# A change to a kernel

A Trainium2 kernel in Tile. Each change is traced through the code before it is run; then its result is given, and at the end why.

## The inputs

From the reference program:

~~~python
D_MODEL = 1024
BATCH = 1
SEQ = 512
DEPTH = 1
HEAD_DIM = 64
ROPE_THETA = 10000.0
NORM_EPS = 1e-6
NEG_INF = -1e30
DIFF_HEADS = 4
DIFF_V_DIM = 2 * HEAD_DIM
DIFF_WIDTH = DIFF_HEADS * DIFF_V_DIM
Q_BLOCK = 128
NSA_HEADS = 8
NSA_KV_GROUPS = 2
NSA_HEADS_PER_GROUP = NSA_HEADS // NSA_KV_GROUPS
NSA_WIDTH = NSA_HEADS * HEAD_DIM
KV_COLS = NSA_KV_GROUPS * HEAD_DIM
CMP_BLOCK = 32
CMP_STRIDE = 16
CMP_HIDDEN = 4 * HEAD_DIM
SLC_BLOCK = 64
SLC_TOPK = 16
WINDOW = 512
NSA_Q_BLOCK = 64
N_BRANCHES = 3
MIX_WIDTH = DIFF_WIDTH + NSA_WIDTH
IN_COLS = 2 * DIFF_HEADS * 2 * HEAD_DIM + DIFF_WIDTH + NSA_WIDTH + 6 * KV_COLS + NSA_HEADS * N_BRANCHES
D_FF = ((8 * D_MODEL + 3 * 256 - 1) // (3 * 256)) * 256
DEPTH_2 = 2
N_EVEN = (DEPTH_2 + 1) // 2
N_ODD = DEPTH_2 // 2
D_CONV_A = D_MODEL // 2
N_FOX_HEADS = (D_MODEL // 2) // HEAD_DIM
D_FOX = N_FOX_HEADS * HEAD_DIM
SHORT_CONV_WIDTH = 3
CONFORMER_CONV_WIDTH = 31
BLOCK_Q = 128
_FF_RAW = -(-8 * D_MODEL // 3)
OFF_GB = 0
def setup_inputs(seed=0):
    out = dict(first_inputs(seed))
    for name, value in second_inputs(seed + 1).items():
        if name != "x":
            out[name + "_2"] = value
    return out
def setup_inputs(seed=0):
    import zlib
    import numpy as np
    out = dict(_drawn_inputs(seed))
    spreads = {}
    factors = {'lambda_q2': 8.0,
     'k_cmp_pos': 8.0,
     'b_pw1_2': 5.798,
     'b_dw_2': 3.237,
     'ln_b_2': 6.635,
     'b_pw2_2': 3.814}
    for name, (base, spread) in spreads.items():
        noise = np.random.default_rng([zlib.crc32(name.encode()), seed]).standard_normal(out[name].shape)
        drawn = base * np.exp(spread * noise) if base else spread * noise
        out[name] = jnp.asarray(drawn.astype(out[name].dtype))
    for name, factor in factors.items():
        out[name] = (out[name] * factor).astype(out[name].dtype)
    return out
~~~

## The kernel

This version passes the check below. Parts that the changes do not touch are left out, as marked.

~~~python
from contextlib import ExitStack
from itertools import chain
import numpy as np
import concourse.bass as bass
import concourse.tile as tile
from concourse import mybir
from concourse._compat import with_exitstack
F32 = mybir.dt.float32
F32R = mybir.dt.float32r
BF16 = mybir.dt.bfloat16
AF = mybir.ActivationFunctionType
ALU = mybir.AluOpType
AX = mybir.AxisListType.X
MUL, ADD, SUB = ALU.mult, ALU.add, ALU.subtract
P = 128
S = 512
D = 1024
KC = D // P
# ... lines 19 to 21 left out
EPS = 1e-6
LN_EPS = 1e-5
NEG = -1e30
NC = 31
# ... lines 26 to 61 left out
for _n, _w in (("causal", 128), ("tri", 128), ("bm", 4), ("rowok", 16), ("cmpmask", 512),
               ("cos", 512), ("sin", 512)):
# ... lines 64 to 72 stand in the diff
@with_exitstack
# ... lines 74 to 79 stand in the diff
    whp = ctx.enter_context(tc.tile_pool(name="wh", bufs=3))
    tmpp = ctx.enter_context(tc.tile_pool(name="tmp", bufs=7))
    smp = ctx.enter_context(tc.tile_pool(name="sm", bufs=8))
    statp = ctx.enter_context(tc.tile_pool(name="stat", bufs=2))
    accp = ctx.enter_context(tc.tile_pool(name="accp", bufs=1))
    dramp = ctx.enter_context(tc.tile_pool(name="dram", bufs=1, space=bass.MemoryType.DRAM))
    psum = ctx.enter_context(tc.tile_pool(name="psb", bufs=6, space=bass.MemoryType.PSUM))
    psum_s = ctx.enter_context(tc.tile_pool(name="pss", bufs=2, space=bass.MemoryType.PSUM))
    def blk(dt=F32):
        return blkp.tile([P, 4, S], dt, name="B", tag="B")
    def tmp(dt=F32):
        return tmpp.tile([P, S], dt, name="t", tag="t")
    def small(n=16):
        return smp.tile([P, n], F32, name="sm", tag="sm%d" % n)
    def bank(tag="b"):
        return psum.tile([P, S], F32, name=tag, tag="b")
    def sbank():
        return psum_s.tile([P, S], F32, name="s", tag="s")
    FULL = slice(0, S)
# ... lines 99 to 102 left out
    ident = constp.tile([P, P], F32, name="ident")
# ... lines 104 to 108 left out
    mhalf = constp.tile([P, 4], F32, name="mhalf")
    nc.gpsimd.memset(mhalf, -0.5)
    maskn = constp.tile([P, P], BF16, name="maskn")
# ... lines 112 to 118 left out
    def wload(key, n=1024, lo=None, pool=None):
        raw = rawp.tile([P, 1024], F32, name="raw", tag="raw")
# ... lines 121 to 124 left out
        hi = pool.tile([P, 1024], F32R, name="whi", tag="whi")
# ... lines 126 to 135 left out
    class Act:
        def __init__(self, nch=8):
            self.h = [blk(F32R) for _ in range((nch + 3) // 4)]
            self.l = [blk(F32R) for _ in range((nch + 3) // 4)]
        def hi(self, c, ts=FULL):
            return self.h[c // 4][:, c % 4, ts]
        def lo(self, c, ts=FULL):
            return self.l[c // 4][:, c % 4, ts]
        def put(self, c, src, scale=None, ts=FULL):
            hi, lo = self.hi(c, ts), self.lo(c, ts)
            if scale is None:
                nc.scalar.activation(hi, src, AF.Copy)
                nc.vector.tensor_tensor(lo, src, hi.bitcast(F32), op=SUB)
            else:
                nc.scalar.activation(hi, src, AF.Copy, scale=scale)
                nc.vector.scalar_tensor_tensor(lo, src, scale, hi.bitcast(F32), op0=MUL, op1=SUB)
    def unit_mm(ps, w, act, k0, nk, woff=0, start=True, stop=True, ts=FULL):
# ... lines 153 to 158 stand in the diff
            self.ps = None
        def step(self, act, k, ts):
            if self.ps is None:
# ... lines 162 to 166 left out
        def __init__(self):
            self.acc = accp.tile([P, S], F32, name="acc", tag="acc")
            self.n = {}
            self.extra = [[], []]
        def add(self, src, ts=FULL, last=False):
# ... lines 172 to 187 left out
    def colsum(srcs, tiles=range(4)):
        ps = sbank()
        for i in tiles:
            for k, s in enumerate(srcs):
                nc.tensor.matmul(ps[:, i:i + 1], s[:, i * P:(i + 1) * P], ones[:, 0:1],
                                 start=k == 0, stop=k == len(srcs) - 1)
        return ps
    def bcast(src, tiles=range(4)):
        ps = sbank()
        for i in tiles:
            nc.tensor.transpose(ps[:, i * P:(i + 1) * P], src[:, i:i + 1].to_broadcast([P, P]), ident)
        return ps
    class Rstd:
        def __init__(self, stat):
            self.stat = stat
            self.rc = statp.tile([P, 4], F32, name="rc", tag="rc")
            self.R = statp.tile([P, S], F32, name="R", tag="R")
        def one(self, h):
            t = slice(2 * h, 2 * h + 2)
            ps = colsum([self.stat.acc] + self.stat.extra[h], range(2 * h, 2 * h + 2))
            ms = small(4)
            nc.vector.tensor_scalar(ms[:, t], ps[:, t], 1.0 / D, EPS, op0=MUL, op1=ADD)
            nc.gpsimd.tensor_tensor(self.rc[:, t], ms[:, t], mhalf[:, t], op=ALU.pow)
# ... lines 211 to 222 stand in the diff
        st = Stat() if gpre else None
        rs = Rstd(fst)
# ... lines 225 to 239 left out
        tail = list(tail)
# ... lines 241 to 265 left out
    def out_first(key, kh, act, f, lo=None):
        for mp in range(4):
            w = wload((key, kh, mp), lo=lo)
# ... lines 269 to 277 stand in the diff
        for mp in range(4):
            w = wload((key, kh, mp), pool=whp)
            for mi in range(2):
                m = mp * 2 + mi
                def unit(ts, m=m, mi=mi, w=w):
                    ps = bank("mm")
                    fm = f[m // 4][:, m % 4, ts]
                    unit_mm(ps[:, ts], w, act, 0, 4, woff=mi * 512, ts=ts)
                    nc.vector.tensor_tensor(fm, ps[:, ts], fm, op=ADD)
                    fst.add(fm, ts, last=m == 7)
# ... lines 288 to 293 left out
    def diag_jobs(pool):
# ... lines 295 to 298 left out
        for c in range(KC):
            for i in range(2):
                for q in range(0, NPE[c], 4):
                    n = min(4, NPE[c] - q)
                    t = tmp()
                    nc.gpsimd.tensor_tensor(
                        t[:, :n * P].rearrange("p (k m) -> p k m", k=n), ident.unsqueeze(1).to_broadcast([P, n, P]),
                        wsp[:, i, c * TAPS + q:c * TAPS + q + n].bitcast(F32).unsqueeze(2).to_broadcast([P, n, P]),
                        op=MUL)
# ... lines 308 to 330 stand in the diff
                nc.vector.tensor_tensor(a, pg, R, op=MUL)
                nc.scalar.activation(a, a, AF.Silu)
# ... lines 333 to 338 stand in the diff
                w = wload(("fd", l, t, m), nj * P, pool=whp if t == 2 and m >= 5 else None)
                def down(ts, m=m, w=w, hid=hid, nj=nj, t=t):
                    ps = bank("mm")
# ... lines 342 to 355 left out
        def __init__(self, pool, i):
            self.h = pool.tile([P, 1408], F32R, name="pth%d" % i)
            self.l = pool.tile([P, 1408], F32R, name="ptl%d" % i)
            for t in (self.h, self.l):
                nc.gpsimd.memset(t[:, 0:P].bitcast(F32), 0.0)
# ... lines 361 to 372 left out
        def av(self, out, passes, start, stop):
            n = 0
            for kb, off, w, q0 in self.AV:
                for lhs, which in passes:
                    rhs = (self.h if which == "h" else self.l)[:, off:off + w]
                    nc.tensor.matmul(out[:, q0:], lhs(kb), rhs, start=start and n == 0,
                                     stop=stop and n == 4 * len(passes) - 1)
                    n += 1
# ... lines 381 to 383 left out
        ps = sbank()
# ... lines 385 to 389 left out
    def rows(ppool):
        p = ppool.tile([P, 1280], F32, name="p", tag="p")
        return [p[:, o:o + n] for o, n in ((0, 128), (128, 256), (384, 384), (768, 512))]
    def softmax_rows(ppool, q, k1, k2):
        nm, sm = small(4), small(4)
        ps_ = rows(ppool)
        for i in range(4):
            s, n = scores(q, k1, k2, i, maskn)
            nc.vector.tensor_reduce(nm[:, i:i + 1], s[:, :n], axis=AX, op=ALU.max, negate=True)
            nc.scalar.activation(ps_[i], s[:, :n], AF.Exp, bias=nm[:, i:i + 1], accum_out=sm[:, i:i + 1])
        return ps_, sm
    def fold_halves(av, dst):
# ... lines 402 to 411 stand in the diff
    with ExitStack() as es:
        l1 = es.enter_context(tc.tile_pool(name="l1", bufs=1))
        xs0 = [blk() for i in range(2)]
# ... lines 415 to 429 left out
        st = Stat()
        start = Start((), ())
        start.w = [w0, w1]
        for c in range(KC):
# ... lines 434 to 436 left out
            start.step(act, c, FULL)
        wq = [wload(("in1", "nq0" + n)) for n in "AB"]
        nc.sync.dma_start(out=cols, in_=cols_d)
# ... lines 440 to 450 stand in the diff
            o, n = CONST[name]
            return con[:, o:o + n]
# ... lines 453 to 458 left out
        def proj(key, lo=None):
            w = wload(key, lo=lo)
# ... lines 461 to 468 stand in the diff
            nc.vector.tensor_tensor(t2, B, sR, op=MUL)
            nc.vector.tensor_tensor(t4, B, cR, op=MUL)
            nc.gpsimd.tensor_tensor(t1, t1, t2, op=SUB)
            nc.gpsimd.tensor_tensor(t3, t3, t4, op=ADD)
            sc = 0.125 if q else 1.0
# ... lines 474 to 493 stand in the diff
        nlam = l1.tile([P, 1], F32, name="nlam")
        sub8 = l1.tile([P, 1], F32, name="sub8")
        ptp = es.enter_context(tc.tile_pool(name="pt1", bufs=1))
        pp = es.enter_context(tc.tile_pool(name="p1", bufs=2))
        PTs = [PT(ptp, i) for i in range(NPT1)]
        npt = [0]
        def next_pt():
# ... lines 501 to 507 stand in the diff
        z = tmp()[:, 0:96].rearrange("p (i c) -> p i c", i=4)
        for i in range(4):
            ps = bank("mm")
            token_mm(ps[:, 0:280], act, i, wv, 3, 280)
            src = ps[:, 0:256].rearrange("p (s e) -> p s e", s=4)
# ... lines 513 to 516 left out
        nc.scalar.activation(z, z, AF.Exp, scale=-1.0)
        nc.vector.tensor_scalar(z, z, 1.0, None, op0=ADD)
        nc.vector.reciprocal(gates, z)
        cpp = ExitStack()
# ... lines 521 to 531 left out
        nc.vector.tensor_tensor(vr, pv, R, op=MUL)
        X2b = blk()
        X2 = [[X2b[:, 2 * s + g, :] for g in range(2)] for s in range(2)]
        for g in range(2):
            for sh in range(2):
                n = S - sh
                o = 64 * sh
                for h in range(2):
                    nc.sync.dma_start(out=X2[0][g][o + 32 * h:o + 32 * h + 32, 0:n],
                                      in_=kr[64 * h + 32 * g:64 * h + 32 * g + 32, sh:S])
# ... lines 542 to 548 stand in the diff
        nc.vector.tensor_tensor(lp[:, 0:64], lams[:, 0:64], lams[:, 64:128], op=MUL)
        nc.vector.tensor_tensor(lp[:, 64:128], lams[:, 128:192], lams[:, 192:256], op=MUL)
        nc.vector.tensor_reduce(lam2[:, 0:2], lp[:, 0:128].rearrange("p (a b) -> p a b", a=2), axis=AX, op=ADD)
# ... lines 552 to 558 left out
        def compress(s):
# ... lines 560 to 567 left out
            for w4 in range(4):
                raw = rawp.tile([P, 1024], F32, name="raw", tag="raw")
                nc.sync.dma_start(out=raw, in_=wts[UNITS[("cw1", s, w4)]])
                for j in range(4):
# ... lines 572 to 584 stand in the diff
            hT = cp.tile([P, 2, 62], F32, name="hT%d" % s)
            nc.scalar.activation(hT, pt[:, 0:128].rearrange("p (k n) -> p k n", k=2)[:, :, 0:62], AF.Copy)
            yield
# ... lines 588 to 622 left out
        def cmp_softmax(g):
# ... lines 624 to 651 left out
            yield
            pb = bank("mm")
            for i in range(4):
# ... lines 655 to 797 stand in the diff
    wpools.append(wxp)
    def reload_x(src):
        xs = [blk() for _ in range(2)]
# ... lines 801 to 806 left out
    start, act, st = out_second("wo1", 0, mixd, f, xs, "attn_post", "ffn_pre", ffn_keys(0), starts)
    with tc.tile_pool(name="wsp", bufs=1) as wsp:
        start, act, st = ffn(0, xs, start, act, st, "ffn_post", "mix_pre0",
                             [("in2", n, c) for c in range(2) for n in ("q", "k")], starts, wsp)
    with ExitStack() as es:
        xd = dramp.tile([D, S], F32, name="xd")
        for i in range(2):
            nc.sync.dma_start(out=xd[i * 512:(i + 1) * 512, :].rearrange("(c p) t -> p c t", p=P), in_=xs[i])
# ... lines 815 to 833 stand in the diff
                                               Vv[:, i, :, 0:64].bitcast(F32), op0=MUL, op1=SUB)
# ... lines 835 to 841 stand in the diff
            H, L = tmp(F32R), tmp(F32R)
            nc.scalar.activation(H, t, AF.Copy, scale=sc)
            nc.vector.scalar_tensor_tensor(L, t, sc, H.bitcast(F32), op0=MUL, op1=SUB)
            for a in range(2):
                r = slice(64 * a, 64 * a + 64)
                for dst, (u, v) in zip(dsts, ((H, L), (L, H))):
# ... lines 848 to 857 stand in the diff
        nc.vector.tensor_tensor(az, az, fz, op=ALU.max)
        nc.scalar.activation(az, az, AF.Exp, scale=-1.0)
        nc.scalar.activation(az, az, AF.Ln, bias=ones[:, 0:1])
# ... lines 861 to 868 left out
        cc = l2.tile([P, 4, 8], F32, name="cc")
        ncc = l2.tile([P, 4, 8], F32, name="ncc")
        nc.vector.tensor_copy(cc, pc[:, 0:32].rearrange("p (i h) -> p i h", i=4))
        nc.vector.tensor_scalar(ncc, pc[:, 0:32].rearrange("p (i h) -> p i h", i=4), -1.0, None, op0=MUL)
# ... lines 873 to 902 stand in the diff
            if c == 0:
                mixa.append(Act(4))
            mixa[0].put(c, y)
# ... lines 906 to 959 stand in the diff
                         [(n, c) for c in range(2) for n in ("p1a", "p1g")], starts)
# ... lines 961 to 967 stand in the diff
        s1 = l3.tile([P, S], F32, name="s1")
        mu0 = l3.tile([P, S], F32, name="mu0")
        sqs = Stat()
        def shifted(c):
# ... lines 972 to 988 stand in the diff
            nc.gpsimd.memset(up[:, 0:PAD], 0.0)
            zg, ta = tmp(), tmp()
# ... lines 991 to 1042 left out
        pa = colsum([s1])
        pb = colsum([sqs.acc])
        mud, ms = small(4), small(4)
# ... lines 1046 to 1049 left out
        nc.vector.tensor_tensor(ms, ms, m2, op=SUB)
        rs = small(4)
        nc.gpsimd.tensor_tensor(rs, ms, mhalf, op=ALU.pow)
# ... lines 1053 to 1066 left out
        tail = []
# ... lines 1068 to 1082 left out
    start, act, st = transition(tail, fst, f, xs, "mix_post1", "ffn_pre1", ffn_keys(2), starts)
# ... lines 1084 to 1089 left out
    def put(key, w):
        out[UNITS[key], :, :w.shape[1]] = w
# ... lines 1092 to 1108 left out
    for cc in range(2):
# ... lines 1110 to 1115 left out
    for key, Wo in (("wo1", a["w_out"][0]), ("wo2", a["w_out_2"][0])):
# ... lines 1117 to 1129 left out
        for t, (j0, nj) in enumerate(THIRDS):
# ... lines 1131 to 1149 left out
    def put(name, w):
        o, n = COLS[name]
        out[:, o:o + n] = w
# ... lines 1153 to 1172 left out
    def put(name, w):
        o, n = CONST[name]
        out[:, o:o + n] = w
# ... lines 1176 to 1208 left out
~~~

## The check

Each version is built for the chip and then run in the instruction-level simulator with its race detector on. The run must end, and the outputs must be finite and agree with the reference within bounds. A version can fail by a data race, a semaphore race, a deadlock, NaN or inf, wrong values, a read of memory that it has not written, or a refusal by the build. The simulator fills memory that was never written with NaN and refuses most reads of bytes that still belong to an earlier tile. Tile gives a tile its slot at its first write; tiles of one tag take their slots in the order in which the code first writes them, while other ready work may be reordered; a deadlock over slots is found when the kernel is built. The race detector takes semaphore waits and drains, with what follows from them, as order. Queue order serves between TensorE's matmuls and transposes, except in the row-tile case below; on another engine it does not order a compute instruction's write after an earlier compute instruction's read, whatever the distance. It also counts as data races, when nothing orders them, two engines on one PSUM bank and 32-partition quadrant, reads included; two matmuls from different row tiles of one tiling mode into one bank and quadrant; and two Pool instructions in which different Q7 cores both read or both write the same 16 partitions, the cores being counted from each operand's start partition. A wait on an engine's compute instruction covers its earlier compute instructions. Most reads of SBUF or PSUM bytes last written under another tensor's name are refused, padding included.

## Change 1, to the kernel above

~~~diff
--- before.py
+++ after.py
@@ -64,9 +64,8 @@
     CONST[_n] = (sum(w for _, w in CONST.values()), _w)
 NCONST = sum(w for _, w in CONST.values())
 NPT1 = 1
-FILL = {2: 1, 3: 1, 5: 1, 6: 1, 7: 1, 9: 1, 11: 1, 13: 1, 15: 1}
-FFILL = ((0, 1), (1, 1), (1, 1), (1, 1), (1, 1), (1, 1), (1, 1), (1, 1))
-DFILL = ((1, 1), (1, 1), (2, 1), (1, 1))
+L1_WANT = (0.7,) * 16 + (1.3,)
+L2_WANT = (2.8,)
 NPE = (8,) * 8
 NPOOL = 9
 NDIAG = max(NPE)
@@ -74,6 +73,7 @@
 def kernel_body(ctx: ExitStack, tc: tile.TileContext, xT, cols_d, const_d, cw2_d, wts, outT):
     nc = tc.nc
     from concourse.masks import make_identity
+    ctx.enter_context(tc.manual_schedule(engines={mybir.EngineType.PE}))
     constp = ctx.enter_context(tc.tile_pool(name="const", bufs=1))
     blkp = ctx.enter_context(tc.tile_pool(name="blk", bufs=12))
     rawp = ctx.enter_context(tc.tile_pool(name="raw", bufs=3))
@@ -153,6 +153,38 @@
         hi, lo = w
         mm3(ps, [(hi[:, woff + j * P:woff + (j + 1) * P], lo[:, woff + j * P:woff + (j + 1) * P],
                   act.hi(k0 + j, ts), act.lo(k0 + j, ts)) for j in range(nk)], start, stop)
+    def unit_gen(ps, w, act, nk=KC, k0=0, woff=0, step=1):
+        for j in range(0, nk, step):
+            n = min(step, nk - j)
+            unit_mm(ps, w, act, k0 + j, n, woff + j * P, j == 0, j + n == nk)
+            yield 0.65 * n
+    def token_gen(ps, act, i, wv, step, n):
+        for k in range(0, KC, 2):
+            token_mm(ps, act, i, wv, step, n, (k, k + 1))
+            yield 0.65 * n / 256
+    def run(gen):
+        for _ in gen:
+            pass
+    class Weave:
+        def __init__(self, fill):
+            self.fill = fill
+            self.credit = 0.0
+            self.over = False
+        def want(self, t):
+            self.credit += t
+            while self.credit > 0 and not self.over:
+                c = next(self.fill, None)
+                if c is None:
+                    self.over = True
+                else:
+                    self.credit -= c
+        def until(self, cond):
+            while not cond() and not self.over:
+                c = next(self.fill, None)
+                if c is None:
+                    self.over = True
+                else:
+                    self.credit -= c
     class Start:
         def __init__(self, keys, pools):
             self.w = [wload(k, pool=p) for k, p in zip(keys, pools)]
@@ -211,12 +243,16 @@
         def two(self, h):
             pr = bcast(self.rc, range(2 * h, 2 * h + 2))
             nc.scalar.activation(self.R[:, HALF[h]], pr[:, HALF[h]], AF.Copy)
-        def whole(self):
-            for h in range(2):
-                self.one(h)
-            for h in range(2):
-                self.two(h)
-            return self.rc, self.R
+        def within(self, gen, n1, n2):
+            n = 0
+            for _ in gen:
+                n += 1
+                if n == n1:
+                    self.one(0)
+                    self.one(1)
+                if n == n2:
+                    self.two(0)
+                    self.two(1)
     def transition(tail, fst, f, xs, gpost, gpre, start_keys, start_pools):
         start = Start(start_keys, start_pools) if gpre else None
         act = Act() if gpre else None
@@ -269,9 +305,8 @@
             for mi in range(2):
                 m = mp * 2 + mi
                 ps = bank("mm")
-                unit_mm(ps, w, act, 0, 4, woff=mi * 512)
+                yield from unit_gen(ps, w, act, 4, 0, mi * 512)
                 nc.scalar.activation(f[m // 4][:, m % 4, :], ps, AF.Copy)
-            yield
     def out_second(key, kh, act, f, xs, gpost, gpre, start_keys, start_pools):
         fst = Stat()
         tail = []
@@ -308,23 +343,28 @@
                     nc.sync.dma_start(out=dscr[c, i, :, q * P:(q + n) * P], in_=t[:, :n * P])
                     yield
     def ffn(l, xs, start, act, st, gpost, gpre, start_keys, start_pools, extra=None):
-        _, R = Rstd(st).whole()
+        rs = Rstd(st)
+        R = rs.R
         f = [blk() for _ in range(2)]
         fst = None
         tail = []
         jobs = diag_jobs(extra) if extra else iter(())
-        def unit(key):
-            w = wload(key)
-            ps = bank("mm")
-            unit_mm(ps, w, act, 0, KC)
-            return ps
+        def pair(j):
+            res = []
+            for n in ("fg", "fu"):
+                w = wload((n, l, j))
+                ps = bank("mm")
+                yield from unit_gen(ps, w, act, step=2)
+                res.append(ps)
+            pairs[j] = res
+        pairs = {j: start.ps[2 * j:2 * j + 2] for j in range(2)}
+        rs.within(pair(2), 2, 4)
         for t, (j0, nj) in enumerate(THIRDS):
             hid = Act(nj)
             for j in range(j0, j0 + nj):
-                if j < 2:
-                    pg, pu = start.ps[2 * j], start.ps[2 * j + 1]
-                else:
-                    pg, pu = unit(("fg", l, j)), unit(("fu", l, j))
+                if j not in pairs:
+                    run(pair(j))
+                pg, pu = pairs.pop(j)
                 for _ in range(3):
                     next(jobs, None)
                 a, b = tmp(), tmp()
@@ -333,6 +373,8 @@
                 nc.vector.tensor_tensor(b, pu, R, op=MUL)
                 nc.gpsimd.tensor_tensor(a, a, b, op=MUL)
                 hid.put(j - j0, a)
+            if t < 2:
+                run(pair(j0 + nj))
             if t == 2:
                 fst = Stat()
             for m in range(KC):
@@ -402,10 +444,35 @@
         t = tmp()
         nc.scalar.activation(t[0:64], av[64:128], AF.Copy)
         nc.vector.tensor_tensor(dst, av[0:64], t[0:64], op=ADD)
-    def token_mm(ps, act, i, wv, step, n):
+    def token_mm(ps, act, i, wv, step, n, ks=range(KC)):
         mm3(ps, [(act.hi(k)[:, i * P:(i + 1) * P], act.lo(k)[:, i * P:(i + 1) * P],
                   wv[k // step][0][:, (k % step) * n:(k % step) * n + n],
-                  wv[k // step][1][:, (k % step) * n:(k % step) * n + n]) for k in range(KC)])
+                  wv[k // step][1][:, (k % step) * n:(k % step) * n + n]) for k in ks],
+            ks[0] == 0, ks[-1] == KC - 1)
+    def pipeline(units, fil, want, hooks={}):
+        prev, tail = None, iter(())
+        for k, u in enumerate(units + [None]):
+            w = want[min(k, len(want) - 1)]
+            if k in hooks:
+                hooks[k]()
+            if prev:
+                prev.turn()
+            for i in range(4):
+                if u:
+                    u.score(i)
+                if i or not u:
+                    adv(tail)
+                    fil(k).want(w)
+            run(tail)
+            if prev:
+                tail = iter(prev.apply())
+                adv(tail)
+                fil(k).want(w)
+            prev = u
+        run_spaced(tail, fil(k), w)
+    def run_spaced(gen, fil, w):
+        for _ in gen:
+            fil.want(w)
     def adv(gen, n=1):
         for _ in range(n):
             next(gen, None)
@@ -440,11 +507,10 @@
         nc.sync.dma_start(out=cR, in_=const_d[:, 788:788 + S])
         nc.sync.dma_start(out=sR, in_=const_d[:, 788 + S:788 + 2 * S])
         nc.sync.dma_start(out=con, in_=const_d[:, 0:788])
-        pq = []
-        for w in wq:
-            pq.append(bank("mm"))
-            unit_mm(pq[-1], w, act, 0, KC)
-        rc, R = Rstd(st).whole()
+        pq = [bank("mm"), bank("mm")]
+        rs = Rstd(st)
+        rs.within(chain(unit_gen(pq[0], wq[0], act), unit_gen(pq[1], wq[1], act)), 4, 8)
+        rc, R = rs.rc, rs.R
         nc.vector.tensor_tensor(cR, cR, R, op=MUL)
         nc.vector.tensor_tensor(sR, sR, R, op=MUL)
         def cst(name):
@@ -461,8 +527,16 @@
             ps = bank("mm")
             unit_mm(ps, w, act, 0, KC)
             return ps
-        def rope_pair(name, q, AB=None, lo=None):
-            A, B = AB or (proj(("in1", name + "A"), lo), proj(("in1", name + "B"), lo))
+        def rope_gen(name, q, lo=None):
+            ws = [wload(("in1", name + n), lo=lo) for n in "AB"]
+            ps = []
+            for w in ws:
+                ps.append(bank("mm"))
+                yield from unit_gen(ps[-1], w, act)
+            scr[name] = rope_pair(name, q, ps)
+        scr = {}
+        def rope_pair(name, q, AB):
+            A, B = AB
             t1, t2, t3, t4 = tmp(), tmp(), tmp(), tmp()
             nc.vector.tensor_tensor(t1, A, cR, op=MUL)
             nc.vector.tensor_tensor(t3, A, sR, op=MUL)
@@ -474,20 +548,20 @@
             for t, h in ((t1, t2), (t3, t4)):
                 nc.scalar.activation(h.bitcast(F32R), t, AF.Copy, scale=sc)
                 nc.vector.scalar_tensor_tensor(t, t, sc, h, op0=MUL, op1=SUB)
-            scr = dramp.tile([4, P, S], F32, name="scr_" + name)
+            d = dramp.tile([4, P, S], F32, name="scr_" + name)
             for i, t in enumerate((t2, t4, t1, t3)):
-                nc.sync.dma_start(out=scr[i], in_=t)
-            return scr
-        def load_rows(scr, order):
+                nc.sync.dma_start(out=d[i], in_=t)
+            return d
+        def load_rows(d, order):
             t = blk(F32R)
             for n, i in enumerate(order):
                 nc.sync.dma_start(out=t[32 * n:32 * n + 32].bitcast(F32),
-                                  in_=scr[i].rearrange("(m r) t -> r m t", m=4))
+                                  in_=d[i].rearrange("(m r) t -> r m t", m=4))
             return t
-        def load_q(scr):
-            return load_rows(scr, (0, 1, 2, 3))
-        def load_k(scr):
-            return load_rows(scr, (0, 1, 2, 3)), load_rows(scr, (2, 3, 0, 1))
+        def load_q(d):
+            return load_rows(d, (0, 1, 2, 3))
+        def load_k(d):
+            return load_rows(d, (0, 1, 2, 3)), load_rows(d, (2, 3, 0, 1))
         VC = [l1.tile([P, 4, P], F32R, name="vc%d" % g) for g in range(2)]
         PC = [[l1.tile([P, S], F32R, name="pc%d%d" % (g, i)) for i in range(2)] for g in range(2)]
         gates = l1.tile([P, 4, 24], F32, name="gates")
@@ -501,7 +575,7 @@
             npt[0] += 1
             return PTs[npt[0] % len(PTs)]
         KA, KB = load_k(rope_pair("ks", False, start.ps[0:2]))
-        Q = [load_q(rope_pair("nq0", True, pq)), None]
+        Q = [load_q(rope_pair("nq0", True, pq))]
         VV = blk(F32R)
         VVv = VV.rearrange("p k (s e) -> p k s e", s=4)
         wv = [wload(("vg", i), n) for i, n in enumerate((840, 840, 560))]
@@ -542,7 +616,7 @@
                 nc.sync.dma_start(out=X2[1][g][o:o + 64, 0:n], in_=vr[64 * g:64 * g + 64, sh:S])
         cw2 = cp.tile([P, 2, 2, 64], F32, name="cw2")
         nc.sync.dma_start(out=cw2, in_=cw2_d)
-        scr_q1 = rope_pair("nq1", True)
+        run(rope_gen("nq1", True))
         lp = tmp()
         lam2 = small(4)
         lams = col("lam", 0, 256)
@@ -572,13 +646,13 @@
                     jj = w4 * 4 + j
                     nc.tensor.matmul(ph[0:62, 0:256], bl[:, jj, :], raw[:, j * 256:(j + 1) * 256],
                                      start=jj == 0, stop=jj == 15)
-            yield
             e = tmp()[0:62, 0:256]
             hs = tmp()[0:62, 0:256]
             nc.scalar.activation(e, ph[0:62, 0:256], AF.Exp, scale=-1.0)
             nc.vector.tensor_scalar(e, e, 1.0, None, op0=ADD)
             nc.vector.reciprocal(e, e)
             nc.vector.tensor_tensor(hs, ph[0:62, 0:256], e, op=MUL)
+            yield
             pt = bank("mm")
             for k in range(2):
                 nc.tensor.transpose(pt[:, k * 64:k * 64 + 62], hs[:, k * P:(k + 1) * P], ident[0:62, 0:62])
@@ -655,143 +729,149 @@
                 nc.tensor.transpose(pb[:, i * P:(i + 1) * P], e[:, i * P:(i + 1) * P], ident)
             nc.scalar.activation(PC[g][0], pb, AF.Copy)
             nc.vector.tensor_tensor(PC[g][1], pb, PC[g][0].bitcast(F32), op=SUB)
-        sd = {}
         gp = nc.gpsimd
-        def dv_proj(c):
+        dvt, f1 = [], []
+        def dv_gen(c):
+            if not dvt:
+                dvt.extend((blk(F32R), blk(F32R)))
             wv = [wload(("dv", c, i), lo=gp) for i in range(2)]
             for i in range(4):
                 ps = bank("mm")
-                token_mm(ps[:, 0:256], act, i, wv, 4, 256)
+                yield from token_gen(ps[:, 0:256], act, i, wv, 4, 256)
                 dh = dvt[0][:, i, c * 256:(c + 1) * 256]
                 nc.scalar.activation(dh, ps[:, 0:256], AF.Copy, scale=rc[:, i:i + 1])
                 nc.vector.scalar_tensor_tensor(dvt[1][:, i, c * 256:(c + 1) * 256], ps[:, 0:256], rc[:, i:i + 1],
                                                dh.bitcast(F32), op0=MUL, op1=SUB)
-                if i < 3:
-                    yield
-        def filler():
-            for n in ("dq0", "dk0"):
-                sd[n] = rope_pair(n, n[1] == "q", lo=gp)
+        c0, c1 = compress(0), compress(1)
+        fil = Weave(chain(rope_gen("dq0", True, gp), rope_gen("dk0", False, gp)))
+        adv(c0)
+        adv(c1)
+        fil.want(2.6)
+        adv(c0)
+        fil.want(2.6)
+        adv(c1)
+        adv(c0)
+        fil.want(2.6)
+        adv(c1)
+        fil.want(2.6)
+        Q.append(load_q(scr["nq1"]))
+        sm0 = cmp_softmax(0)
+        adv(sm0)
+        sm1 = cmp_softmax(1)
+        adv(sm1)
+        fil.want(2.6)
+        adv(sm0)
+        adv(sm1)
+        fil.want(5.2)
+        adv(sm0)
+        adv(sm1)
+        cpp.close()
+        fil.want(100)
+        mixn = Act(4)
+        mixd = Act(4)
+        qk = {}
+        nsa_o = {}
+        class NsaUnit:
+            def __init__(self, g, hh, src):
+                self.g, self.hh, self.src = g, hh, src
+            def score(self, i):
+                g, hh, src = self.g, self.hh, self.src
+                kx = src * 2 + g
+                if i == 0:
+                    self.nm, self.sm, self.p = small(4), small(4), rows(pp)
+                s, n = scores(Q[g][:, hh, :], KA[:, kx, :], KB[:, kx, :], i, maskn)
+                nm = self.nm[:, i:i + 1]
+                nc.vector.tensor_reduce(nm, s[:, :n], axis=AX, op=ALU.max, negate=True)
+                nc.scalar.activation(self.p[i], s[:, :n], AF.Exp, bias=nm, accum_out=self.sm[:, i:i + 1])
+                if i == 3:
+                    fac = small(4)
+                    nc.vector.reciprocal(fac, self.sm)
+                    nc.vector.tensor_tensor(fac, fac, gates[:, :, (4 * g + hh) * 3 + 1 + src], op=MUL)
+                    for i in range(4):
+                        nc.vector.tensor_scalar(self.p[i], self.p[i], fac[:, i:i + 1], None, op0=MUL)
+            def turn(self):
+                self.pt = next_pt()
+                self.pt.fill(self.p)
+            def apply(self):
+                g, hh, src = self.g, self.hh, self.src
+                if src == 0:
+                    nsa_o["av"] = bank("av")
+                av = nsa_o["av"]
+                lv = lambda kb: VVv[:, kb, src * 2 + g, :]
+                self.pt.av(av, [(lv, "h"), (lv, "l")], src == 0, False)
+                if src == 1:
+                    nc.tensor.matmul(av, VC[g][:, hh, :], PC[g][0], start=False, stop=False)
+                    nc.tensor.matmul(av, VC[g][:, hh, :], PC[g][1], start=False, stop=True)
+                    if hh % 2 == 0:
+                        nsa_o["o"] = tmp()
+                    o = nsa_o["o"]
+                    r0 = 64 * (hh % 2)
+                    fold_halves(av, o[r0:r0 + 64])
+                    if hh % 2:
+                        mixn.put((4 * g + hh) // 2, o)
+                return ()
+        def load_d(i):
+            qk[i] = (load_q(scr["dq%d" % i]),) + load_k(scr["dk%d" % i])
+        class DiffUnit:
+            def __init__(self, hd):
+                self.hd = hd
+            def score(self, i):
+                hd = self.hd
+                if i == 0:
+                    self.s0, self.s1, self.f1, self.nm = small(4), small(4), small(4), small(8)
+                    self.p = rows(pp)
+                QD, KDa, KDb = qk[hd // 2]
+                n = (i + 1) * P
+                p1 = tmp()[:, :n]
+                for m, (p, sm) in enumerate(((self.p[i], self.s0), (p1, self.s1))):
+                    mm = 2 * (hd % 2) + m
+                    s, n = scores(QD[:, mm, :], KDa[:, mm, :], KDb[:, mm, :], i, maskn)
+                    nm = self.nm[:, 4 * m + i:4 * m + i + 1]
+                    nc.vector.tensor_reduce(nm, s[:, :n], axis=AX, op=ALU.max, negate=True)
+                    nc.scalar.activation(p, s[:, :n], AF.Exp, bias=nm, accum_out=sm[:, i:i + 1])
+                fi = self.f1[:, i:i + 1]
+                nc.vector.reciprocal(fi, self.s1[:, i:i + 1])
+                nc.vector.scalar_tensor_tensor(fi, fi, nlam, self.s0[:, i:i + 1], op0=MUL, op1=MUL)
+                nc.vector.scalar_tensor_tensor(self.p[i], p1, fi, self.p[i], op0=MUL, op1=ADD)
+                if i == 3:
+                    self.f0 = small(4)
+                    nc.vector.reciprocal(self.f0, self.s0)
+            def turn(self):
+                self.pt = next_pt()
+                self.pt.fill(self.p)
+            def apply(self):
+                hd, f0 = self.hd, self.f0
+                av = bank("av")
+                lh = lambda kb: dvt[0][:, kb, hd * P:(hd + 1) * P]
+                ll = lambda kb: dvt[1][:, kb, hd * P:(hd + 1) * P]
+                self.pt.av(av, [(lh, "h"), (lh, "l"), (ll, "h")], True, True)
+                sq = tmp()
+                nc.scalar.activation(sq, av, AF.Square)
                 yield
-            dvt.extend((blk(F32R), blk(F32R)))
-            yield from dv_proj(0)
-            yield
-            for n in ("dq1", "dk1"):
-                sd[n] = rope_pair(n, n[1] == "q", lo=gp)
+                cs = colsum([sq])
+                ms = small(4)
+                nc.vector.tensor_tensor(ms, f0, f0, op=MUL)
+                nc.vector.scalar_tensor_tensor(ms, cs[:, 0:4], 1.0 / P, ms, op0=MUL, op1=MUL)
+                nc.vector.tensor_scalar(ms, ms, EPS, None, op0=ADD)
+                w = small(4)
+                nc.gpsimd.tensor_tensor(w, ms, mhalf, op=ALU.pow)
+                nc.vector.tensor_tensor(w, w, f0, op=MUL)
                 yield
-            yield from dv_proj(1)
-            yield
-        def filler_out():
+                pr = bcast(w)
+                rd = tmp()
+                nc.scalar.activation(rd, pr, AF.Copy)
+                o = tmp()
+                nc.vector.scalar_tensor_tensor(o, av, sub8, rd, op0=MUL, op1=MUL)
+                mixd.put(hd, o)
+        def out_gen():
             f1.extend(blk() for _ in range(2))
             yield from out_first("wo1", 1, mixn, f1, lo=gp)
-        dvt, f1 = [], []
-        mixn = Act(4)
-        fil = filler()
-        def nsa_unit(av, g, hh, src):
-            h = 4 * g + hh
-            kx = src * 2 + g
-            ps_, sm = softmax_rows(pp, Q[g][:, hh, :], KA[:, kx, :], KB[:, kx, :])
-            fac = small(4)
-            nc.vector.reciprocal(fac, sm)
-            nc.vector.tensor_tensor(fac, fac, gates[:, :, h * 3 + 1 + src], op=MUL)
-            for i in range(4):
-                nc.vector.tensor_scalar(ps_[i], ps_[i], fac[:, i:i + 1], None, op0=MUL)
-            pt = next_pt()
-            pt.fill(ps_)
-            lv = lambda kb: VVv[:, kb, kx, :]
-            pt.av(av, [(lv, "h"), (lv, "l")], src == 0, False)
-        def nsa_close(av, g, hh, o):
-            nc.tensor.matmul(av, VC[g][:, hh, :], PC[g][0], start=False, stop=False)
-            nc.tensor.matmul(av, VC[g][:, hh, :], PC[g][1], start=False, stop=True)
-            r0 = 64 * (hh % 2)
-            fold_halves(av, o[r0:r0 + 64])
-            if hh % 2:
-                mixn.put((4 * g + hh) // 2, o)
-        c0, c1 = compress(0), compress(1)
-        for g in range(2):
-            for hh in range(4):
-                if hh % 2 == 0:
-                    o = tmp()
-                av = bank("av")
-                for src in range(2):
-                    nsa_unit(av, g, hh, src)
-                    u = 8 * g + 2 * hh + src
-                    if u == 0:
-                        adv(c0)
-                        adv(fil)
-                        adv(c0)
-                        adv(c1)
-                        adv(c0)
-                    elif u == 1:
-                        adv(c1)
-                        adv(fil)
-                        adv(c1)
-                        sm0 = cmp_softmax(0)
-                        adv(sm0, 3)
-                        Q[1] = load_q(scr_q1)
-                    elif u == 4:
-                        sm1 = cmp_softmax(1)
-                        adv(sm1, 3)
-                        cpp.close()
-                        adv(fil)
-                    else:
-                        adv(fil, FILL.get(u, 0))
-                nsa_close(av, g, hh, o)
-        fil = chain(fil, filler_out())
-        mixd = Act(4)
-        qk = {}
-        def load_d(i):
-            while "dk%d" % i not in sd:
-                next(fil)
-            qk[i] = (load_q(sd["dq%d" % i]),) + load_k(sd["dk%d" % i])
+        units = [NsaUnit(g, hh, src) for g in range(2) for hh in range(4) for src in range(2)]
+        units += [DiffUnit(hd) for hd in range(4)]
+        fil = Weave(chain(dv_gen(0), rope_gen("dq1", True, gp), rope_gen("dk1", False, gp), dv_gen(1)))
         load_d(0)
-        for hd in range(4):
-            if hd == 1:
-                load_d(1)
-            QD, KDa, KDb = qk[hd // 2]
-            s0, s1 = small(4), small(4)
-            f1_, nm = small(4), small(8)
-            p0 = rows(pp)
-            for i in range(4):
-                n = (i + 1) * P
-                p1 = tmp()[:, :n]
-                for m, (p, sm) in enumerate(((p0[i], s0), (p1, s1))):
-                    mm = 2 * (hd % 2) + m
-                    s, n = scores(QD[:, mm, :], KDa[:, mm, :], KDb[:, mm, :], i, maskn)
-                    nmi = nm[:, 4 * m + i:4 * m + i + 1]
-                    nc.vector.tensor_reduce(nmi, s[:, :n], axis=AX, op=ALU.max, negate=True)
-                    nc.scalar.activation(p, s[:, :n], AF.Exp, bias=nmi, accum_out=sm[:, i:i + 1])
-                fi = f1_[:, i:i + 1]
-                nc.vector.reciprocal(fi, s1[:, i:i + 1])
-                nc.vector.scalar_tensor_tensor(fi, fi, nlam, s0[:, i:i + 1], op0=MUL, op1=MUL)
-                nc.vector.scalar_tensor_tensor(p0[i], p1, fi, p0[i], op0=MUL, op1=ADD)
-            f0 = small(4)
-            nc.vector.reciprocal(f0, s0)
-            adv(fil, DFILL[hd][0])
-            pt = next_pt()
-            pt.fill(p0)
-            av = bank("av")
-            lh = lambda kb: dvt[0][:, kb, hd * P:(hd + 1) * P]
-            ll = lambda kb: dvt[1][:, kb, hd * P:(hd + 1) * P]
-            pt.av(av, [(lh, "h"), (lh, "l"), (ll, "h")], True, True)
-            sq = tmp()
-            nc.scalar.activation(sq, av, AF.Square)
-            cs = colsum([sq])
-            ms = small(4)
-            nc.vector.tensor_tensor(ms, f0, f0, op=MUL)
-            nc.vector.scalar_tensor_tensor(ms, cs[:, 0:4], 1.0 / P, ms, op0=MUL, op1=MUL)
-            nc.vector.tensor_scalar(ms, ms, EPS, None, op0=ADD)
-            w = small(4)
-            nc.gpsimd.tensor_tensor(w, ms, mhalf, op=ALU.pow)
-            nc.vector.tensor_tensor(w, w, f0, op=MUL)
-            pr = bcast(w)
-            rd = tmp()
-            nc.scalar.activation(rd, pr, AF.Copy)
-            o = tmp()
-            nc.vector.scalar_tensor_tensor(o, av, sub8, rd, op0=MUL, op1=MUL)
-            mixd.put(hd, o)
-            adv(fil, DFILL[hd][1])
-        for _ in fil:
-            pass
+        pipeline(units, lambda u: fil, L1_WANT, {17: lambda: (fil.want(100), load_d(1), fil.__init__(out_gen()))})
+        fil.want(100)
         f = f1
     wxp = ctx.enter_context(tc.tile_pool(name="wx", bufs=3))
     starts = (wxp, wxp, wxp, whp)
@@ -815,19 +895,20 @@
         l2 = es.enter_context(tc.tile_pool(name="l2", bufs=1))
         ptp = es.enter_context(tc.tile_pool(name="pt2", bufs=1))
         pp = es.enter_context(tc.tile_pool(name="p2", bufs=2))
-        rc, R = Rstd(st).whole()
+        rs = Rstd(st)
+        rc, R = rs.rc, rs.R
         def proj2(key, lo=None):
             w = wload(key, lo=lo)
             ps = bank("mm")
-            unit_mm(ps, w, act, 0, KC)
+            yield from unit_gen(ps, w, act)
             return ps
         fl = l2.tile([P, 4, 8], F32, name="fl")
-        def vproj(wv, n, step):
+        def v_gen(wv, n, step):
             V = blk(F32R)
             Vv = V.rearrange("p k (s e) -> p k s e", s=4)
             for i in range(4):
                 ps = bank("mm")
-                token_mm(ps[:, 0:n], act, i, wv, step, n)
+                yield from token_gen(ps[:, 0:n], act, i, wv, step, n)
                 src = ps[:, 0:256].rearrange("p (s e) -> p s e", s=4)
                 nc.scalar.activation(Vv[:, i, :, 0:64], src, AF.Copy, scale=rc[:, i:i + 1])
                 nc.vector.scalar_tensor_tensor(Vv[:, i, :, 64:128], src, rc[:, i:i + 1],
@@ -835,7 +916,8 @@
                 if n == 264:
                     nc.vector.scalar_tensor_tensor(fl[:, i, :], ps[:, 256:264], rc[:, i:i + 1], col("b_f", 0, 8),
                                                    op0=MUL, op1=ADD)
-            return Vv
+            Vf.append(Vv)
+        Vf = []
         def split2(c, ps, sc, dsts):
             t = tmp()
             nc.vector.tensor_tensor(t, ps, R, op=MUL)
@@ -848,10 +930,15 @@
                     nc.sync.dma_start(out=dst[0:64, 2 * (c % 2) + a, :].bitcast(F32), in_=u[r].bitcast(F32))
                     nc.sync.dma_start(out=dst[64:128, 2 * (c % 2) + a, :].bitcast(F32), in_=v[r].bitcast(F32))
         QF, KF = [blk(F32R)], [(blk(F32R), blk(F32R))]
-        for c in range(2):
-            split2(c, start.ps[2 * c], -0.125, QF)
-            split2(c, start.ps[2 * c + 1], 1.0, KF[0])
-        Vf = [vproj([wload(("vf", i), n, pool=whp) for i, n in enumerate((792, 792, 528))], 264, 3)]
+        vg = v_gen([wload(("vf", i), n, pool=whp) for i, n in enumerate((792, 792, 528))], 264, 3)
+        def pieces():
+            for k, t in enumerate(vg):
+                yield t
+                if k == 7:
+                    for c in range(2):
+                        split2(c, start.ps[2 * c], -0.125, QF)
+                        split2(c, start.ps[2 * c + 1], 1.0, KF[0])
+        rs.within(pieces(), 3, 6)
         fz = fl.rearrange("p i h -> p (i h)")
         az, mz = small(32), small(32)
         nc.vector.tensor_scalar(az, fz, -1.0, None, op0=MUL)
@@ -873,30 +960,31 @@
         PTs = [PT(ptp, i) for i in range(1)]
         mixb = Act(4)
         npt = 0
+        gp = nc.gpsimd
         def qk_more(c):
             if c == 2:
                 QF.append(blk(F32R))
                 KF.append((blk(F32R), blk(F32R)))
-            split2(c, proj2(("in2", "q", c), nc.gpsimd), -0.125, [QF[1]])
-            yield
-            split2(c, proj2(("in2", "k", c), nc.gpsimd), 1.0, KF[1])
+            ps = yield from proj2(("in2", "q", c), gp)
+            split2(c, ps, -0.125, [QF[1]])
+            ps = yield from proj2(("in2", "k", c), gp)
+            split2(c, ps, 1.0, KF[1])
+        mixa = []
         def conv_chunk(c):
-            up = upp.tile([P, S + 2], F32, name="up")
+            up = l2.tile([P, S + 2], F32, name="up")
             nc.gpsimd.memset(up[:, 0:2], 0.0)
-            pgc = proj2(("in2", "gc", c), nc.gpsimd)
+            pgc = yield from proj2(("in2", "gc", c), gp)
             t = tmp()
             nc.vector.tensor_tensor(t, pgc, R, op=MUL)
             nc.gpsimd.tensor_tensor(t, t, R, op=MUL)
-            yield
-            pxa = proj2(("in2", "xa", c), nc.gpsimd)
+            pxa = yield from proj2(("in2", "xa", c), gp)
             nc.vector.tensor_tensor(up[:, 2:], pxa, t, op=MUL)
             y = tmp()
             ws = lambda k: col("w_short", c * 3 + k)
             nc.vector.tensor_scalar(y, up[:, 0:S], ws(0), None, op0=MUL)
             nc.vector.scalar_tensor_tensor(y, up[:, 1:S + 1], ws(1), y, op0=MUL, op1=ADD)
             nc.vector.scalar_tensor_tensor(y, up[:, 2:S + 2], ws(2), y, op0=MUL, op1=ADD)
-            yield
-            pgb = proj2(("in2", "gb", c), nc.gpsimd)
+            pgb = yield from proj2(("in2", "gb", c), gp)
             t = tmp()
             nc.vector.tensor_tensor(t, pgb, R, op=MUL)
             nc.gpsimd.tensor_tensor(y, y, t, op=MUL)
@@ -906,54 +994,56 @@
         def filler2():
             for c in (2, 3):
                 yield from qk_more(c)
-                yield
-            wv = [wload(("v2", i), pool=whp, lo=nc.gpsimd) for i in range(2)]
-            Vf.append(vproj(wv, 256, 4))
-            yield
+            wv = [wload(("v2", i), pool=whp, lo=gp) for i in range(2)]
+            yield from v_gen(wv, 256, 4)
             for c in range(4):
                 yield from conv_chunk(c)
-                yield
-        mixa = []
-        upp = l2
-        fil = filler2()
-        for h in range(8):
-            q, ka, kb = QF[h // 4][:, h % 4, :], KF[h // 4][0][:, h % 4, :], KF[h // 4][1][:, h % 4, :]
-            if h % 2 == 0:
-                o = tmp()
-            adv(fil, FFILL[h][0])
-            ck = bank("ck")
-            for i in range(4):
-                nc.tensor.transpose(ck[:, i * P:(i + 1) * P], cc[:, i, h:h + 1].to_broadcast([P, P]), ident)
-            nm, sm = small(4), small(4)
-            ps_ = rows(pp)
-            for i in range(4):
+        class FoxUnit:
+            def __init__(self, h):
+                self.h = h
+            def score(self, i):
+                h = self.h
+                if i == 0:
+                    self.nm, self.sm, self.p = small(4), small(4), rows(pp)
+                    self.ck = bank("ck")
+                    for j in range(4):
+                        nc.tensor.transpose(self.ck[:, j * P:(j + 1) * P],
+                                            cc[:, j, h:h + 1].to_broadcast([P, P]), ident)
+                q, ka, kb = QF[h // 4][:, h % 4, :], KF[h // 4][0][:, h % 4, :], KF[h // 4][1][:, h % 4, :]
                 s, n = scores(q, ka, kb, i, maskp)
-                p = ps_[i]
-                nc.scalar.activation(p, ck[:, :n], AF.Identity, bias=ncc[:, i, h:h + 1])
-                nc.vector.tensor_tensor_reduce(p, s[:, :n], p, 1.0, 3.0e38, op0=ADD, op1=ALU.min,
-                                               accum_out=nm[:, i:i + 1])
-                nc.scalar.activation(p, p, AF.Exp, scale=-1.0, bias=nm[:, i:i + 1], accum_out=sm[:, i:i + 1])
-            fac = small(4)
-            nc.vector.reciprocal(fac, sm)
-            for i in range(4):
-                nc.vector.tensor_scalar(ps_[i], ps_[i], fac[:, i:i + 1], None, op0=MUL)
-            pt = PTs[npt % len(PTs)]
-            npt += 1
-            pt.fill(ps_)
-            av = bank("av")
-            adv(fil, FFILL[h][1])
-            lv = lambda kb_, h=h: Vf[h // 4][:, kb_, h % 4, :]
-            pt.av(av, [(lv, "h"), (lv, "l")], True, True)
-            r0 = 64 * (h % 2)
-            fold_halves(av, o[r0:r0 + 64])
-            if h % 2:
-                mixb.put(h // 2, o)
-        for _ in fil:
-            pass
+                p, nm = self.p[i], self.nm[:, i:i + 1]
+                nc.scalar.activation(p, self.ck[:, :n], AF.Identity, bias=ncc[:, i, h:h + 1])
+                nc.vector.tensor_tensor_reduce(p, s[:, :n], p, 1.0, 3.0e38, op0=ADD, op1=ALU.min, accum_out=nm)
+                nc.scalar.activation(p, p, AF.Exp, scale=-1.0, bias=nm, accum_out=self.sm[:, i:i + 1])
+                if i == 3:
+                    fac = small(4)
+                    nc.vector.reciprocal(fac, self.sm)
+                    for i in range(4):
+                        nc.vector.tensor_scalar(self.p[i], self.p[i], fac[:, i:i + 1], None, op0=MUL)
+            def turn(self):
+                self.pt = PTs[0]
+                self.pt.fill(self.p)
+            def apply(self):
+                h = self.h
+                av = bank("av")
+                lv = lambda kb: Vf[h // 4][:, kb, h % 4, :]
+                self.pt.av(av, [(lv, "h"), (lv, "l")], True, True)
+                if h % 2 == 0:
+                    fox_o["o"] = tmp()
+                o = fox_o["o"]
+                r0 = 64 * (h % 2)
+                fold_halves(av, o[r0:r0 + 64])
+                if h % 2:
+                    mixb.put(h // 2, o)
+                return ()
+        fox_o = {}
+        fil = Weave(filler2())
+        fil.want(5.2)
+        pipeline([FoxUnit(h) for h in range(8)], lambda u: fil, L2_WANT, {4: lambda: fil.until(lambda: len(Vf) == 2)})
+        fil.want(1000)
         mixa = mixa[0]
         f = [blk() for _ in range(2)]
-        for _ in out_first("wo2", 1, mixb, f):
-            pass
+        run(out_first("wo2", 1, mixb, f))
     xs = reload_x(xd)
     start, act, st = out_second("wo2", 0, mixa, f, xs, "mix_post0", "ffn_pre0", ffn_keys(1), starts)
     start, act, st = ffn(1, xs, start, act, st, "ffn_post0", "mix_pre1",
@@ -961,7 +1051,8 @@
     with ExitStack() as es:
         l3 = es.enter_context(tc.tile_pool(name="l3", bufs=1))
         upp = es.enter_context(tc.tile_pool(name="up", bufs=2))
-        _, R = Rstd(st).whole()
+        rs = Rstd(st)
+        R = rs.R
         cv = [blk() for _ in range(2)]
         PAD = TAPS - 1
         s0 = l3.tile([P, S], F32, name="s0")
@@ -972,17 +1063,22 @@
             d = cv[c // 4][:, c % 4, :]
             nc.vector.tensor_tensor(d, d, mu0, op=SUB)
             sqs.add(d)
+        pairs = {c: start.ps[2 * c:2 * c + 2] for c in range(2)}
+        def pair(c):
+            res = []
+            for n in ("p1a", "p1g"):
+                w = wload((n, c))
+                ps = bank("mm")
+                yield from unit_gen(ps, w, act, step=2)
+                res.append(ps)
+            pairs[c] = res
         for c in range(KC):
-            if c < 2:
-                pa, pg = start.ps[2 * c], start.ps[2 * c + 1]
-            else:
-                pa, pg = [], []
-                for n, l in (("p1a", pa), ("p1g", pg)):
-                    w = wload((n, c))
-                    ps = bank("mm")
-                    unit_mm(ps, w, act, 0, KC)
-                    l.append(ps)
-                pa, pg = pa[0], pg[0]
+            if c + 2 < KC:
+                if c == 0:
+                    rs.within(pair(2), 2, 4)
+                else:
+                    run(pair(c + 2))
+            pa, pg = pairs.pop(c)
             up = upp.tile([P, PAD + S], F32, name="up", tag="up")
             uh = upp.tile([P, PAD + S], F32R, name="uh", tag="uh")
             ul = upp.tile([P, PAD + S], F32R, name="ul", tag="ul")
~~~

### Trace

1. The diff, hunk by hunk:
- Constants: fill counts become credits `L1_WANT`, `L2_WANT`.
- `manual_schedule` on PE: TensorE runs in written order.
- `unit_gen`, `token_gen`, `Weave`: matmul groups cut into pieces, each holding a tag "b" bank (6 bufs) across yields.
- `Rstd.within`: `rc`, `R` made inside another generator.
- `out_first`, `ffn`: pieces; `ffn` issues one pair of banks ahead at its start and before the down projections of its first two thirds.
- `token_mm` takes `ks`; `pipeline` overlaps units.
- Layer 1 projections: `rope_gen`, `scr` as a dict, `Q` grown by append.
- `compress`: one yield moves.
- Layer 1 attention: `NsaUnit`, `DiffUnit`, `load_d(0)` ahead of the pipeline; tags "B" (12 bufs), "t" (7), "sm4" (8), "p" (2).
- Layer 2: `v_gen`, `pieces`, `FoxUnit`, `filler2`.
- Layer 3: `pairs`, one pair ahead.

2. Accumulation flags across pieces. `unit_gen` passes `j == 0` and `j + n == nk`; with nk=8, step=2 the trips j=0,2,4,6 give start only at 0 and stop only at 6. `token_mm` gives `ks[0] == 0, ks[-1] == KC - 1`: (0,1) starts, (6,7) stops. Could an interleaved group clear another's bits? The Trainium skill's PSUM page says a `first_mm` clears bits in its own 2 KiB bank only. Each group takes its own `bank()`, a whole [P,512] fp32 bank, so no group clears another's.

3. `within`: is `R` written before it is read? In `ffn`, `pair(2)` has 8 yields and `within(...,2,4)` writes `rc` after yield 2 and `R` after yield 4; the first `pg * R` is issued after `within` returns. In layer 2, `pieces` has 16 yields. The first read of `rc` comes on resuming after yield 4, with `rc` written at 3; `split2` runs after yield 8, with `R` written at 6. Layer 1's chain has 16 yields against 4 and 8. All are written first.

4. Banks in `ffn` and layer 2's start. `start.ps` holds 4, `pair(2)` adds 2: six. The seventh, `pair(3)`, comes after j=0 has consumed two. In `pieces`, 4 + token banks i=0 and i=1 make six, and i=2 comes after the `split2` calls. Both fit.

5. Layer 1 before the pipeline: which tag "B" tiles are live? `act = Act()` is 2 hi + 2 lo = 4, needed by every remaining filler projection. `KA, KB` are 2 (`load_k` makes two `load_rows`), `Q[0]` 1, `VV` 1, `Q[1]` 1: total 9. `X2b` serves `compress` and may be taken as released; `xs0` may too. Then `load_d(0)` stands before `pipeline(...)`: `load_q` 1 + `load_k` 2 = 3. Sum 12, equal to `bufs=12`. `mixn` and `mixd` are not yet written, so they hold none.

6. Who takes the next "B" slots? The new `fil` begins with `dv_gen(0)`, which makes `dvt` with two `blk(F32R)`, first written when token block i=0 is evacuated: `dvt[0]` by the ScalarE copy, `dvt[1]` by the VectorE `scalar_tensor_tensor`, which also reads `ps`. These are the 13th and 14th. Which of the 12 can leave?
- `qk[0]` is read by units 16 and 17.
- `KA`, `KB` are read by units 0 to 15.
- `VV` is read by `apply` up to unit 15.
- `Q[1]` is read by units 8 to 15.
- `act` is read by all later filler.
- `Q[0]` leaves first, after unit 7 has scored at trip k=7.

So `dvt[0]` cannot be written before TensorE passes k=7, and `dvt[1]` not before about k=15. Until then the banks of `dv_gen(0)` cannot be released.

7. Does TensorE reach k=7? Credits: `L1_WANT` 0.7. Trip k=0 gives three wants (2.1); each later trip up to k=15 gives three before `apply` and one after (2.8). Cumulative: k=0 2.1, k=3 10.5, k=4 13.3, k=5 16.1. Filler costs: `dv_gen(0)` is 4 blocks × 4 pieces × 0.65 = 10.4; `rope_gen("dq1")` is 5.2 for A, then 5.2 for B.
- By the end of k=3 the four blocks have been issued, each in its own bank, none released (step 6): 4 banks.
- During k=4 A runs: 5 banks. It stays past k=5, since its readers in `rope_pair(name, q, ps)` first write "t" tiles, and these come behind the one of unit 5's `fold_halves`, at k=6.
- In k=5, after three wants (15.4), `apply` of unit 4 takes `nsa_o["av"] = bank("av")`, since `src == 0`: 6 banks. The last want brings 16.1, past 15.6, so B's first matmul is issued: a 7th bank.

8. Can anything free a bank for B at that point? The unit 4 `av` is read by `fold_halves` only after unit 5's `apply` adds the closing matmuls, at k=6, later on TensorE. A's readers wait for that `fold_halves`, whose "t" tile is first written before theirs. The four `dv` banks wait for `dvt`, hence for scores of k=7 and k=15, also later on TensorE. Could the builder move k=6 and k=7 ahead of B? The version before had that freedom, where 13 "B" tiles (9 + `dvt` 2 + `mixn` 2) could still be ordered; here `manual_schedule(engines={mybir.EngineType.PE})` fixes TensorE's order, as the credit scheme supposes. The circle is closed: B's bank → `dvt` slot → `Q[0]` release → unit 7's scores → behind B in the queue. The unseen `PT.fill` could use only more banks, never fewer.

9. Is the count sensitive? Even one spare "B" slot would serve `dvt[0]` only; the `ps` banks also need the VectorE write into `dvt[1]`. Two spare slots would be needed, and step 6 names a later reader for each of the twelve.

10. Remaining places. Layer 2 has a similar overrun: `act` 4, `QF`/`KF` 3 + 3, two V tiles = 12, then `mixb`. There the waiting writer is `mixb.put`, which holds only a `tmp`, not a bank; `QF[0]`/`KF[0]` leave after unit 3's scores at k=3, which TensorE can reach. The "p" tag needs at most prev and current rows, 2 of 2. "sm4" with `DiffUnit` peaks around 7 of 8. New operands keep the old engines, and GpSimd gets no PSUM operand.

11. Weighing: no race or unwritten read was found in the printed lines. The slot circle of steps 5 to 8 follows from written order alone, so it holds on every schedule and would be found when the kernel is built. The forecast is a deadlock over the "B" and "b" slots in the layer 1 pipeline, near k=5.

Verdict before the run: it deadlocks (chance of passing: 6 in 100).

### Result

The version deadlocked.

~~~text
DeadlockException: Deadlock detected!
Tile B_1110 (needed by I-1202, InstActivation from kernel.py::742) is waiting for a slot of tag 'B' (without tag= or offset=, a tile's tag is its name) of pool 'blk' (bufs=12); all of that tag's slots are held by B_1080, B_1085, B_1090, B_138, B_139, B_140, B_141, B_365, B_370, B_394, B_399, B_933.
Tile whi_1781 (needed by I-1783, InstActivation from kernel.py::127) is waiting for a slot of tag 'whi' (without tag= or offset=, a tile's tag is its name) of pool 'wh' (bufs=3); all of that tag's slots are held by whi_1444, whi_1450, whi_1775.
Tile pt_1458 (needed by I-1459, InstMatmult from kernel.py::408) is waiting for a slot of tag 'b' of pool 'psb' (bufs=6); all of that tag's slots are held by av_1431, mm_1124, mm_1204, mm_1293, mm_1387, mm_1454.
Tile raw_2679 (needed by I-2680, InstDMACopy from kernel.py::121) is waiting for a slot of tag 'raw' (without tag= or offset=, a tile's tag is its name) of pool 'raw' (bufs=3); all of that tag's slots are held by raw_1779, raw_2100, raw_2106.
If the tiles on a line above must be live at the same time, raise bufs= for their tag or give some of them another tag.
  line 1301, in kernel: with tile.TileContext(nc, schedule_with_timeline_sim=True) as tc:
~~~

## Trying a fix

Steps 5 to 8 found it: B_1110 is `dvt[0]`; B_1080, B_1085 and B_1090 are likely the early `qk[0]`. The seventh bank asked for is pt_1458, likely `turn`'s fill, earlier than step 7's. `load_d(0)` must follow `dvt` and `mixn`; only unit 16 needs it.

~~~diff
--- before.py
+++ after.py
@@ -821,4 +821,6 @@
                     self.s0, self.s1, self.f1, self.nm = small(4), small(4), small(4), small(8)
                     self.p = rows(pp)
+                if not qk:
+                    load_d(0)
                 QD, KDa, KDb = qk[hd // 2]
                 n = (i + 1) * P
@@ -870,5 +872,4 @@
         units += [DiffUnit(hd) for hd in range(4)]
         fil = Weave(chain(dv_gen(0), rope_gen("dq1", True, gp), rope_gen("dk1", False, gp), dv_gen(1)))
-        load_d(0)
         pipeline(units, lambda u: fil, L1_WANT, {17: lambda: (fil.want(100), load_d(1), fil.__init__(out_gen()))})
         fil.want(100)
~~~

Nine live tiles plus `dvt` make eleven, so the `dv_gen` banks drain. `mixn` makes thirteen: its low half waits for `Q[0]` after unit 7's scores, holding a "t" tile but no bank. By k=16 `act`, `KA`, `KB` and `Q[1]` have had their last reads, leaving room for `qk[0]`; `load_d(1)` then fits too. The risk is a later slot circle or race that this deadlock hid, chiefly in layers 2 and 3 or left-out lines; passing is likelier than not. Chance of passing: 73 in 100.

The patched version passed the check.

The patched version passed the check; it was not run on a chip. The patch cures the fault for the check: the build no longer meets the slot circle. It gives up having `qk[0]` written before the pipeline: `load_d(0)` now stands directly before unit 16's first scores. The plan's "only unit 16 needs it" is false: units 16 and 17 both read `qk[0]`, and unit 16 is the first. A hook at k=15 is another place for it, untested. The reading of pt_1458 rests on the left-out `PT.fill`; that of the three holders rests on step 5's count and the order of the numbers in the message. The forecast's feared later faults did not appear.

## Why change 1 failed

The deciding rule, from the code and the message: a bank is freed only after its reader, and that reader waits for a tile slot. If the slot's own release stands later in TensorE's fixed order than a request for a bank, and all of the tag's banks are held and none can be freed before that request, the circle closes.

Before the change `load_d(0)` stood after the loop over the NSA heads, so `qk[0]` came behind `dvt` and `mixn` in the order of first writes and could not take the slots that they needed.

On a chip. The build stops while the instructions are being ordered, so no program exists and nothing reaches a chip.

The trace in hindsight. Steps 5 and 6 decided it on the slots, and the twelve holders of step 5 fit those in the message. Their words that every remaining or later filler needs `act` are too wide: `out_gen` reads `mixn`.

Step 7 is false in "During k=4 A runs: 5 banks". At k=3 the total 10.5 exceeds 10.4, so A starts there, after unit 2's `av`, and makes six. Its "B's first matmul is issued: a 7th bank" is false: the seventh is pt_1458, likely unit 3's fill at k=4. Step 8's circle, drawn through B's bank, and step 11's "near k=5" inherit this; the circle runs through the bank of pt_1458, and the stop is likely at k=4.

Steps 7 and 8 rested on the left-out `PT.fill` and on how `manual_schedule` orders TensorE. The result settles step 5's doubt: neither `X2b` nor `xs0` holds a slot. Step 10's layer 2 overrun was not reached in the failing run; the patched version keeps those lines and passed. Step 1's "one pair ahead" is false for layer 3, where `pair(c + 2)` is issued before pair `c` is read, two pairs ahead.

To carry over. When projections are woven into a fixed TensorE order, list the live tiles of the tag that the evacuation writes to, and find which later instruction frees a slot. Then count the banks held until that instruction, those that each unit takes included.
